# A change to a kernel

A Trainium2 kernel in raw Bass. Each change is traced through the code before it is run; then its result is given, and at the end why.

## The inputs

From the reference program:

~~~python
D_MODEL = 1024
BATCH = 1
SEQ = 256
DEPTH = 2
EPS = 1e-6
HEAD_DIM = 64
ATT_HEADS = 4
ATT_WIDTH = ATT_HEADS * HEAD_DIM
DILATED_PATTERNS = ((128, 1), (512, 4), (2048, 16))
ATT_BLOCK = 128
REL_BUCKETS = 32
REL_MAX_DISTANCE = 2048
GLA_HEADS = 4
GLA_DK = 64
GLA_DV = 128
GLA_RANK = 16
GLA_TAU = 16.0
GLA_CHUNK = 64
CONV_CH = 256
CONV_WIDTH = 3
MIX_WIDTH = ATT_WIDTH + GLA_HEADS * GLA_DV + CONV_CH
SPLIT_SIZES = (ATT_WIDTH, ATT_WIDTH, ATT_WIDTH,
               GLA_HEADS * GLA_DK, GLA_HEADS * GLA_DK,
               GLA_HEADS * GLA_DV, GLA_HEADS * GLA_DV,
               GLA_RANK,
               CONV_CH, CONV_CH, CONV_CH)
IN_COLS = 3 * ATT_WIDTH + 2 * GLA_HEADS * GLA_DK + 2 * GLA_HEADS * GLA_DV + GLA_RANK + 3 * CONV_CH
FFN_DENSE = 2816
N_EXPERTS = 8
TOP_K = 2
FFN_EXPERT = 3584
N_DENSE = (DEPTH + 1) // 2
N_MOE = DEPTH // 2
kernel_name = "hybrid_dilated_gla_shortconv_moe"
_drawn_inputs = setup_inputs
def setup_inputs(seed: int = 0) -> dict:
    key = jax.random.key(seed)
    ks = jax.random.split(key, 20)
    f32 = jnp.float32
    def nrm(k, shape, fan_in):
        return jax.random.normal(k, shape, f32) * fan_in ** -0.5
    def gain(k, shape):
        return 1.0 + 0.02 * jax.random.normal(k, shape, f32)
    return {
        "x": jax.random.normal(ks[0], (BATCH, SEQ, D_MODEL), f32),
        "w_mix_in": nrm(ks[1], (DEPTH, D_MODEL, IN_COLS), D_MODEL),
        "w_mix_out": nrm(ks[2], (DEPTH, MIX_WIDTH, D_MODEL), MIX_WIDTH),
        "g_mix": gain(ks[3], (DEPTH, D_MODEL)),
        "rel_bias": 0.2 * jax.random.normal(ks[4], (REL_BUCKETS, ATT_HEADS), f32),
        "gla_w_gate": nrm(ks[5], (DEPTH, GLA_RANK, GLA_HEADS * GLA_DK), GLA_RANK),
        "gla_b_gate": 0.1 * jax.random.normal(ks[6], (DEPTH, GLA_HEADS * GLA_DK), f32),
        "gla_g_norm": gain(ks[7], (DEPTH, GLA_DV)),
        "conv_w": nrm(ks[8], (DEPTH, CONV_WIDTH, CONV_CH), CONV_WIDTH),
        "g_ffn": gain(ks[9], (DEPTH, D_MODEL)),
        "ffn_w1": nrm(ks[10], (N_DENSE, D_MODEL, FFN_DENSE), D_MODEL),
        "ffn_w3": nrm(ks[11], (N_DENSE, D_MODEL, FFN_DENSE), D_MODEL),
        "ffn_w2": nrm(ks[12], (N_DENSE, FFN_DENSE, D_MODEL), FFN_DENSE),
        "moe_router": nrm(ks[13], (N_MOE, D_MODEL, N_EXPERTS), D_MODEL),
        "moe_w1": nrm(ks[14], (N_MOE, N_EXPERTS, D_MODEL, FFN_EXPERT), D_MODEL),
        "moe_w3": nrm(ks[15], (N_MOE, N_EXPERTS, D_MODEL, FFN_EXPERT), D_MODEL),
        "moe_w2": nrm(ks[16], (N_MOE, N_EXPERTS, FFN_EXPERT, D_MODEL), FFN_EXPERT),
        "g_final": gain(ks[17], (D_MODEL,)),
    }
def setup_inputs(seed=0):
    import zlib
    import numpy as np
    out = dict(_drawn_inputs(seed))
    spreads = {}
    factors = {}
    for name, (base, spread) in spreads.items():
        noise = np.random.default_rng([zlib.crc32(name.encode()), seed]).standard_normal(out[name].shape)
        drawn = base * np.exp(spread * noise) if base else spread * noise
        out[name] = __import__('jax').numpy.asarray(drawn.astype(out[name].dtype))
    for name, factor in factors.items():
        out[name] = (out[name] * factor).astype(out[name].dtype)
    return out
~~~

## The kernel

This version passes the check below. Parts that the changes do not touch are left out, as marked.

~~~python
from contextlib import ExitStack
import numpy as np
import concourse.bass as bass
from concourse import mybir
F32 = mybir.dt.float32
F32R = mybir.dt.float32r
I32 = mybir.dt.int32
U8 = mybir.dt.uint8
ALU = mybir.AluOpType
ACT = mybir.ActivationFunctionType
AX = mybir.AxisListType.X
ds = bass.ds
P = 128
D = 1024
SEQ = 256
NT = SEQ // P
# ... lines 17 to 24 left out
EXPERTS = 8
# ... lines 26 to 28 left out
BLOCK = 2048
LEVELS = 7
GROUPS = 3
CAP = 32 * GROUPS
SWEEPS = -(-SEQ // CAP)
QUARTER = [256, 256, 256, 128]
STEPS = len(QUARTER)
RING = 14
PER_EXPERT = 42
# ... lines 38 to 61 left out
SLOTS = 6
# ... lines 63 to 66 left out
K_COLS = K_LEV + 9 * P
# ... lines 68 to 72 left out
def raw_plan():
    slot, use, before, count, last = {}, {}, {}, [0] * SLOTS, [None] * SLOTS
# ... lines 75 to 79 left out
        use[n], last[s] = count[s], n
# ... lines 81 to 108 left out
def trunk(nc, x_in, w_mix_in, w_mix_out, g_mix, rel_bias, gla_w_gate, gla_b_gate, gla_g_norm, conv_w,
# ... lines 110 to 113 left out
    with ctx:
        at = [(nc.sbuf_base + 31) // 32 * 32]
        def place(name, cols, dt=F32, offset=None):
            size = 1 if dt == U8 else 4
            where = at[0] if offset is None else offset
            t = nc.alloc_sbuf_tensor_at(name, [P, cols], dt, offset=where)
            if offset is None:
                at[0] += (cols * size + 31) // 32 * 32
            return t
# ... lines 123 to 128 left out
        h_at = at[0]
# ... lines 130 to 133 left out
        consts = place("consts", K_COLS - 9 * P)
# ... lines 135 to 166 left out
        pT = place("pT", 1536, offset=base["qT"])
        mixed = [place(f"mixed{i}", 512, offset=base["bias0"] + 2048 * i) for i in range(3)]
        decays = [decay, place("decay_b", 512, offset=base["bias0"] + 2048 * 3)]
        log_hi = place("log_hi", 512, F32R, offset=cross_at)
        setup_sums = place("setup_sums", 9 * P, offset=base["qT"])
        go = place("go", 1024, offset=base["bias0"] + 4 * 2048)
        z_a = place("z_a", 512, offset=base["bias0"] + 4 * 2048 + 3 * 2048 + 4 * 2048)
        z_b = place("z_b", 512, offset=base["bias0"] + 4 * 2048 + 3 * 2048 + 5 * 2048)
        log_a = place("log_a", 512, offset=base["bias0"] + 4 * 2048 + 3 * 2048 + 5 * 2048)
        setup_hot = place("setup_hot", 512, offset=base["bias0"] + 4 * 2048)
        setup_rel = place("setup_rel", 8, offset=base["bias0"] + 5 * 2048)
        setup_bias = place("setup_bias", 512, offset=base["bias0"] + 4 * 2048 + 3 * 2048)
        warm = place("warm", 512, F32R, offset=base["bias0"] + 9 * 2048)
        setup_masks = place("setup_masks", LEVELS * P, I32, offset=base["bias0"] + 4 * 2048 + 3 * 2048 + 4 * 2048)
        setup_router = place("setup_router", 64, offset=base["bias0"] + 5 * 2048 + 256)
# ... lines 182 to 187 left out
        dense_end = at[0]
        at[0] = ffn_arena
        xe_all = place("xe_all", EXPERTS * KD * CAP)
        xe = place("xe", KD * CAP)
        gate_at = at[0]
        gate = [place(f"gate{i}", GROUPS * 256) for i in range(2)]
# ... lines 194 to 200 stand in the diff
        ring_at = [raw_at, raw_at + 8192, raw_at + 2 * 8192]
        ring_at += [w_at[i % 2] + 8192 * (1 + i // 2) for i in range(10)] + [w_at[0]]
        ring = [place(f"ring{i}", BLOCK, offset=ring_at[i]) for i in range(RING)]
        diag = place("diag", EXPERTS * SEQ, F32R, offset=w_at[1])
        place_rows = place("place_rows", EXPERTS * SEQ, offset=w_at[1])
        assert max(mix_end, dense_end, moe_end) <= nc.sbuf_usable_end, (mix_end, dense_end, moe_end)
        xn_hi = place("xn_hi", NT * D, F32R, offset=f_at)
        xn_lo = place("xn_lo", NT * D, F32R, offset=f_at + 4 * NT * D)
# ... lines 209 to 219 left out
        small2 = nc.alloc_sbuf_tensor_at("small2", [P, 64], F32, offset=max(mix_end, dense_end, moe_end))
        assert max(mix_end, dense_end, moe_end) + 64 * 4 + 512 + 64 <= nc.sbuf_usable_end
        gates, place1, most = small2[:, 0:16], small2[:, 16:32], small2[:, 48:49]
        most_int = nc.alloc_sbuf_tensor_at("most_int", [P, 8], I32, offset=max(mix_end, dense_end, moe_end) + 256)
        ones = nc.alloc_sbuf_tensor_at("ones", [P, P], F32, offset=max(mix_end, dense_end, moe_end) + 288)
        psum = ctx.enter_context(nc.psum_tensor("psum", [P, 8 * 512], F32))
        bank = [psum[:, 512 * i:512 * (i + 1)] for i in range(8)]
        bias_dram = nc.dram_tensor("bias_by_distance", [P, NH * 512], F32).ap()
        bias_once = nc.dram_tensor("bias_once", [NH, 512], F32).ap()
        def sem(name):
            return ctx.enter_context(nc.semaphore(name))
        raw_full = [sem(f"raw_full{i}") for i in range(SLOTS)]
        hi_ready, lo_ready, block_used = sem("hi_ready"), sem("lo_ready"), sem("block_used")
        raw_first, hi_first, lo_first = sem("raw_first"), sem("hi_first"), sem("lo_first")
        bias_spread = sem("bias_spread")
        warm_set, g_ps = sem("warm_set"), sem("g_ps")
        x_loaded = [sem(f"x_loaded{t}") for t in range(NT)]
        consts_loaded, tables_loaded, params_loaded = sem("consts_loaded"), sem("tables_loaded"), sem("params_loaded")
        hot_loaded, first_gains, gains_loaded = sem("hot_loaded"), sem("first_gains"), sem("gains_loaded")
        gate_loaded = sem("gate_loaded")
        bias_ps, bias_sb, bias_stored, bias_loaded = (sem(n) for n in ("bias_ps", "bias_sb", "bias_stored", "bias_loaded"))
        ones_set, power_set, router_split = sem("ones_set"), sem("power_set"), sem("router_split")
        masks_set, c_ps, c_sb, sums_set = sem("masks_set"), sem("c_ps"), sem("c_sb"), sem("sums_set")
        x_ready, squares, means, roots, h_ready = (sem(n) for n in ("x_ready", "squares", "means", "roots", "h_ready"))
        hT_ps, hT_hi, hT_ready = sem("hT_ps"), sem("hT_hi"), sem("hT_ready")
        q_ps, glr_ps, gq_ps, z_ps = (sem(n) for n in ("q_ps", "glr_ps", "gq_ps", "z_ps"))
        qk_sb, glr_sb, cin_sb, gqk_sb, av_sb, ln_sb = (sem(n) for n in ("qk_sb", "glr_sb", "cin_sb", "gqk_sb", "av_sb", "ln_sb"))
        log_ready, log_cast, log_split = sem("log_ready"), sem("log_cast"), sem("log_split")
        e_ps, decay_sb, level_sb, s_ps, s_sb = (sem(n) for n in ("e_ps", "decay_sb", "level_sb", "s_ps", "s_sb"))
        att_ps, logits_sb, top_sb, exp_sb, prob_ready = (sem(n) for n in ("att_ps", "logits_sb", "top_sb", "exp_sb", "prob_ready"))
        pT_ps, pT_sb, atto_ps = sem("pT_ps"), sem("pT_sb"), sem("atto_ps")
        gv_ps, gv_sb, gr_ps, gr_sb, gr_silu = (sem(n) for n in ("gv_ps", "gv_sb", "gr_ps", "gr_sb", "gr_silu"))
        conv_sb, o_ps, sq8_sb, ms8_sb, rs8_sb, go_sb, go_ps, out_ps = (
            sem(n) for n in ("conv_sb", "o_ps", "sq8_sb", "ms8_sb", "rs8_sb", "go_sb", "go_ps", "out_ps"))
        mix_hi, mix_ready = sem("mix_hi"), sem("mix_ready")
        h1_ps, h3_ps, silu_sb, g_ready, gT_ps, gT_h, gT_ready, y_ps = (
            sem(n) for n in ("h1_ps", "h3_ps", "silu_sb", "g_ready", "gT_ps", "gT_h", "gT_ready", "y_ps"))
        logit_ps, gdiff_sb, gexp_sb, chosen_sb, place_ps, place_sb, count_sb, xn_h, xn_ready = (
            sem(n) for n in ("logit_ps", "gdiff_sb", "gexp_sb", "chosen_sb", "place_ps", "place_sb", "count_sb", "xn_h", "xn_ready"))
        moe_full = [sem(f"moe_full{i}") for i in range(RING)]
        moe_used, e_silu, e_g, e_gT_ps, e_gT = (sem(n) for n in ("moe_used", "e_silu", "e_g", "e_gT_ps", "e_gT"))
# ... lines 261 to 266 stand in the diff
        stored = sem("stored")
        def ident():
            return consts[:, K_ID:K_ID + P]
        def until_now():
            return sums[:, (LEVELS + 1) * P:(LEVELS + 2) * P].bitcast(F32)
        def halves(tile_, i):
            return tile_.rearrange("p (n two h) -> p n two h", two=2, h=1 << i)
        def level_banks(n):
            o = 512 * (4, 2)[n % 2]
            return psum[:, o:o + 1024]
        def quarter(f, j, t):
            return f[:, 4 * j * SEQ:4 * (j + 1) * SEQ].rearrange("p (k s) -> p k s", k=4)[:, :, t * P:(t + 1) * P]
        def four(b):
            return b[:].rearrange("p (k s) -> p k s", k=4)
# ... lines 281 to 286 stand in the diff
        def by_group(tile_, width):
            return tile_.rearrange("p (g c) -> p g c", g=GROUPS)[:, :, 0:width]
        def gathered_into(half, k):
            o = half * 4 * KD * CAP
            return xe_all[:, o:o + 4 * KD * CAP].rearrange("p (e c) -> p e c", e=4)[:, :, k * CAP:(k + 1) * CAP]
        def gathered_from(k):
            return bank[k][:, 0:4 * CAP].rearrange("p (e c) -> p e c", e=4)
# ... lines 294 to 300 left out
        def _(sp):
            def fill(n, src, rows, cols, turn=0, per=0, uses=0):
# ... lines 303 to 305 left out
                until = None if before is None else sp.lower_val(per * turn + before + 1)
                load = sp.dma_start(dst, src)
                if until is not None:
                    load.wait_op(lo_ready, until, "sem-ge")
# ... lines 310 to 312 left out
            def mixer(l):
                b = BASE[l]
                w = ktiles(w_mix_in[l])
                for i, (c, nc_, k, nk) in enumerate(MIX_IN):
                    if l == 0 and i == 0:
                        sp.dma_start(raw[raw_slot[0]][:, 0:4 * nc_].rearrange("p (k c) -> p k c", k=4),
                                     w[:, 0:4, c:c + nc_]).then_inc(raw_first, 16)
                        sp.dma_start(raw[raw_slot[0]][:, 4 * nc_:8 * nc_].rearrange("p (k c) -> p k c", k=4),
                                     w[:, 4:8, c:c + nc_]).then_inc(raw_full[raw_slot[0]], 16)
                        continue
                    if l == 0 and i == 3:
                        sp.dma_start(setup_sums[:], consts_in[:, K_LEV:]).then_inc(tables_loaded, 16)
                        sp.dma_start(consts[:, P:], consts_in[:, P:K_LEV]).then_inc(tables_loaded, 16)
                    fill(b + i, w[:, k:k + nk, c:c + nc_], nk, nc_)
                wo = w_mix_out[l]
                for i, r in enumerate(OUT_ROWS):
                    fill(b + N_IN + i, ktiles(wo[r:r + 2 * P, :]), 2, D)
            def dense_chunk(c, turn):
                n = DENSE0 + 6 * c
                cols = ds(turn * FC + c * FC, FC)
                for i, w in enumerate((ffn_w1, ffn_w3)):
                    for k in range(2):
                        if c == 0 and i == 1 and k == 1:
                            sp.wait_ge(mix_ready, 4)
# ... lines 337 to 340 left out
            def free_slot(f, turn):
                slot = f % RING
                if f < RING and slot < RAW_FIXED:
                    sp.wait_ge(lo_ready, MOE0 - RAW_FIXED + slot + 1)
                elif f < RING:
                    sp.wait_ge(block_used, MOE0 - SLOTS + 1 + (slot - RAW_FIXED) // 2)
                return ring[slot], sp.lower_val(PER_EXPERT * turn + (f + 1))
            def load_up(f, e, turn, j, some=None):
                nk = 1 if j < STEPS - 1 else 2
                cols = 4 * QUARTER[j]
                for b in some or range(KD // nk):
                    to, until = free_slot(f + b, turn)
                    to = to[:].rearrange("p (k i c) -> p k i c", k=nk, i=2)
                    for i, w in enumerate((moe_w1, moe_w3)):
                        src = w[0].rearrange("e (k p) c -> p e k c", p=P)
                        src = src[:, ds(turn + e, 1), nk * b:nk * (b + 1), 1024 * j:1024 * j + cols]
                        sp.dma_start(to[:, :, i, :], src.rearrange("p e k c -> p (e k) c")
                                     ).wait_op(moe_used, until, "sem-ge").then_inc(moe_full[(f + b) % RING], 16)
            def load_down(f, e, turn, j):
                w = moe_w2[0].rearrange("e (k p) c -> p e k c", p=P)
                for b in range(4 if j < STEPS - 1 else 2):
                    to, until = free_slot(f + b, turn)
                    for i in range(2):
                        k = 8 * j + 2 * b + i
                        sp.dma_start(to[:, D * i:D * (i + 1)], w[:, ds(turn + e, 1), k, :].rearrange("p e c -> p (e c)")
                                     ).wait_op(moe_used, until, "sem-ge").then_inc(moe_full[(f + b) % RING], 16)
            def expert(sweep, e, turn=0, last=False):
                f = PER_SWEEP * sweep + 8 + PER_EXPERT * e
# ... lines 369 to 374 left out
                if last:
# ... lines 376 to 380 left out
            def sweep_experts(sweep):
                load_up(PER_SWEEP * sweep, 0, 0, 0)
                with sp.Fori(0, EXPERTS - 1) as e:
                    expert(sweep, 0, turn=e)
                expert(sweep, EXPERTS - 1, last=True)
            sp.dma_start(g_row[0:1, :], g_mix[0:1, :]).then_inc(first_gains, 16)
            for t in range(NT):
                sp.dma_start(x[:, t * D:(t + 1) * D], x_in[0, t * P:(t + 1) * P, :]).then_inc(x_loaded[t], 16)
            sp.dma_start(consts[:, 0:P], consts_in[:, 0:P]).then_inc(consts_loaded, 16)
# ... lines 390 to 392 left out
            with sp.Fori(0, DENSE_FULL - 3) as c:
# ... lines 394 to 397 left out
                fill(n + i, ktiles(w[0])[:, :, DENSE_FULL * FC:], KD, HALF)
            fill(n + 2, ktiles(ffn_w2[0][DENSE_FULL * FC:, :]), 2, D)
            mixer(1)
            sweep_experts(0)
            sp.wait_ge(count_sb, 1)
            count = sp.value_load(most_int[0:1, 0:1], min_val=0, max_val=SEQ)
# ... lines 404 to 409 stand in the diff
            sp.wait_ge(stored, 16 * NT)
        @block.gpsimd
        def _(pool):
            def gains(row):
                pool.dma_start(g_row[:], bass.AP(tensor=row.tensor, offset=row.offset, ap=[[0, P], [1, D]])
                               ).then_inc(gains_loaded, 16)
# ... lines 416 to 419 left out
            def bias_tiles(l):
                for i, (tile_, n) in enumerate(((bias0, P), (bias1, 2 * P))):
                    src = bass.AP(tensor=bias_dram.tensor, offset=255 - P * i, ap=[[NH * 512 - 1, P], [512, NH], [1, n]])
                    pool.dma_start(tile_[:].rearrange("p (h s) -> p h s", h=NH), src).then_inc(bias_loaded, 16)
            def root(i):
                for t in range(NT):
                    pool.wait_ge(means, 2 * i + t + 1)
                    nc.gpsimd.tensor_tensor(rs[:, t:t + 1], ms[:, t:t + 1], power[:, 0:1], ALU.pow).then_inc(roots, 1)
# ... lines 428 to 431 left out
            root(0)
# ... lines 433 to 442 left out
            pool.dma_start(bias_dram, bass.AP(tensor=bias_once.tensor, offset=bias_once.offset, ap=[[0, P], [1, NH * 512]])
# ... lines 444 to 450 left out
            pool.wait_ge(h_ready, 2)
            gains(g_ffn[0])
            head_roots(0)
            root(1)
            pool.wait_ge(h_ready, 4)
            gains(g_mix[1])
            root(2)
            pool.wait_ge(x_ready, 4)
            pool.wait_ge(ones_set, 4)
            gate_weights(1)
            bias_tiles(1)
            pool.wait_ge(h_ready, 6)
            gains(g_ffn[1])
            head_roots(1)
            root(3)
# ... lines 466 to 471 stand in the diff
                s, w = raw_slot[n], n % SLOTS
                size = block_size(n)
                act.wait_ge(raw_full[s], 16 * (per // SLOTS) * turn + 16 * raw_use[n])
                if n >= SLOTS:
                    late = 2 if n in (BASE[1] + 1, BASE[1] + 2) else 0
                    act.wait_ge(block_used, per * turn + n - SLOTS + 1 + late)
                nc.scalar.copy(whi[w][:, 0:size], raw[s][:, 0:size]).then_inc(hi_ready, 1)
            def norm_squares(i, t):
                act.wait_ge(x_ready, 2 * (i - 1) + t + 1) if i else act.wait_ge(x_loaded[t], 16)
                nc.scalar.activation(h[:, t * D:(t + 1) * D], x[:, t * D:(t + 1) * D], ACT.Square,
                                     accum_out=sq[:, t:t + 1]).then_inc(squares, 1)
            def turn_hi(i, t):
                for j in range(2):
                    act.wait_ge(hT_ps, 4 * i + 2 * t + j + 1)
                    nc.scalar.copy(quarter(f_hi, j, t), four(bank[2 * t + j])).then_inc(hT_hi, 1)
# ... lines 487 to 491 left out
            def mixer(l):
                b = BASE[l]
                act.wait_ge(gr_ps, l + 1)
                nc.scalar.copy(gr[:, 0:512], bank[4][:]).then_inc(gr_sb, 1)
                act.wait_ge(block_used, b + 1)
                nc.scalar.copy(av[:], bank[5][:]).then_inc(av_sb, 1)
                split(b + 6)
                act.wait_ge(block_used, b + 3)
                nc.scalar.copy(gr[:, 512:1024], bank[6][:]).then_inc(gr_sb, 1)
# ... lines 501 to 504 left out
                nc.scalar.copy(glr[0:RANK, :], bank[2][0:RANK, 0:256]).then_inc(glr_sb, 1)
                act.wait_ge(block_used, b + 5)
                nc.scalar.copy(cin[:], bank[3][:]).then_inc(cin_sb, 1)
# ... lines 508 to 511 left out
                nc.scalar.copy(qT[:], bank[0][:]).then_inc(qk_sb, 1)
                act.wait_ge(block_used, b + 7)
                nc.scalar.copy(kT[:], bank[1][:]).then_inc(qk_sb, 1)
# ... lines 515 to 521 left out
                nc.scalar.copy(log_hi[:], log_a[:]).then_inc(log_cast, 1)
                act.wait_ge(gv_ps, l + 1)
                nc.scalar.copy(gv[:, 0:512], bank[5][:]).then_inc(gv_sb, 1)
# ... lines 525 to 533 left out
                nc.scalar.copy(gv[:, 512:1024], bank[6][:]).then_inc(gv_sb, 1)
# ... lines 535 to 548 left out
                nc.scalar.copy(gkT[:], bank[5][:]).then_inc(gqk_sb, 1)
                for j in range(3):
                    act.wait_ge(pT_ps, 3 * l + j + 1)
                    nc.scalar.copy(pT[:, 512 * j:512 * (j + 1)], bank[j][:]).then_inc(pT_sb, 1)
# ... lines 553 to 562 left out
                nc.scalar.copy(f_hi[:, 0:512], bank[0][:]).then_inc(mix_hi, 1)
                act.wait_ge(conv_sb, l + 1)
                nc.scalar.copy(f_hi[:, 512:1024], cy[:]).then_inc(mix_hi, 1)
# ... lines 566 to 586 left out
                norm_squares(2 * l + 1, 1)
# ... lines 588 to 593 left out
            def d_gT(c, t, turn=0, width=FC):
                act.wait_ge(gT_ps, 2 * turn + 2 * c + t + 1)
                nc.scalar.copy(gT_hi[t][:, 0:width], bank[2 * t][:, 0:width]).then_inc(gT_h, 1)
            def dense_chunk(c, turn=0):
# ... lines 598 to 609 left out
                else:
# ... lines 611 to 614 left out
                    norm_squares(2, 0)
# ... lines 616 to 619 left out
                    norm_squares(2, 1)
# ... lines 621 to 624 left out
            def silu(sweep, j, p, e, turn):
                act.wait_ge(moe_used, blocks_done(sweep, p + PER_EXPERT * e, turn))
                q = QUARTER[j]
                nc.scalar.activation(by_group(gate[j % 2][:], q), banks(j)[:, :, 0:q], ACT.Silu).then_inc(e_silu, 1)
            def turned(sweep, j, e, turn):
                act.wait_ge(e_gT_ps, STEPS * turn + (STEPS * (EXPERTS * sweep + e) + j + 1))
                q = QUARTER[j]
                nc.scalar.copy(by_group(gT[:], q), banks(j)[:, :, 0:q]).then_inc(e_gT, 1)
            def expert(sweep, e, turn=0, last=False):
# ... lines 634 to 640 stand in the diff
                    for k in range(0, KD, 2):
                        act.wait_ge(xe_ps, 2 * KD * sweep + KD * half + k + 1)
                        nc.scalar.copy(gathered_into(half, k), gathered_from(k)).then_inc(xe_act, 1)
                with act.Fori(0, EXPERTS - 1) as e:
                    expert(sweep, 0, turn=e)
                expert(sweep, EXPERTS - 1, last=True)
            for t in range(NT):
                norm_squares(0, t)
            act.wait_ge(raw_first, 16)
            nc.scalar.copy(whi[0][:, 0:1024], raw[raw_slot[0]][:, 0:1024]).then_inc(hi_first, 1)
            turn_hi(0, 0)
            act.wait_ge(raw_full[raw_slot[0]], 16)
            nc.scalar.copy(whi[0][:, 1024:2048], raw[raw_slot[0]][:, 1024:2048]).then_inc(hi_ready, 1)
            turn_hi(0, 1)
            act.wait_ge(bias_ps, 1)
            nc.scalar.copy(setup_bias[0:NH, :], bank[4][0:NH, :]).then_inc(bias_sb, 1)
# ... lines 657 to 659 left out
            nc.scalar.copy(router_hi[:], setup_router[:]).then_inc(router_split, 1)
# ... lines 661 to 667 left out
            dense_chunk(DENSE_FULL - 1)
            dense_chunk(DENSE_FULL)
            mixer(1)
            act.wait_ge(logit_ps, 1)
            for t in range(NT):
                nc.scalar.copy(xn_hi[:, t * D:(t + 1) * D], h[:, t * D:(t + 1) * D]).then_inc(xn_h, 1)
# ... lines 674 to 686 stand in the diff
            def link(ins):
                step[0] += 1
                ins.then_inc(dve_step, 1)
                dve.wait_ge(dve_step, step[0])
            def split(n, turn=0, per=0):
                s, w = raw_slot[n], n % SLOTS
# ... lines 693 to 696 left out
            def rest(dst, src, hi, sem_in, value, sem_out):
                dve.wait_ge(sem_in, value)
                nc.vector.tensor_tensor(dst, src, hi.bitcast(F32), ALU.subtract).then_inc(sem_out, 1)
            def norm_row(i, t):
                dve.wait_ge(squares, 2 * i + t + 1)
                nc.vector.tensor_scalar(ms[:, t:t + 1], sq[:, t:t + 1], 1.0 / D, EPS, ALU.mult, ALU.add).then_inc(means, 1)
                dve.wait_ge(roots, 2 * i + t + 1)
                if i == 0:
                    dve.wait_ge(g_ps, 1)
# ... lines 706 to 712 stand in the diff
                for j in range(2):
                    rest(quarter(f_lo, j, t), four(bank[2 * t + j]), quarter(f_hi, j, t),
                         hT_hi, 4 * i + 2 * t + j + 1, hT_ready)
            def norm(i, t):
                norm_row(i, t)
# ... lines 718 to 720 left out
            def mixer(l):
# ... lines 722 to 730 left out
                rest(log_lo[:], log_a[:], log_hi[:], log_cast, l + 1, log_split)
# ... lines 732 to 850 left out
                for t in range(NT):
# ... lines 852 to 856 left out
                    ins.then_inc(x_ready, 1)
# ... lines 858 to 870 left out
            def dense_chunk(c, turn=0):
# ... lines 872 to 883 left out
                else:
# ... lines 885 to 888 left out
                    for t in range(NT):
# ... lines 890 to 894 left out
                        ins.then_inc(x_ready, 1)
# ... lines 896 to 905 left out
            def picks(half):
                for t in range(NT):
                    o = 4 * CAP * t
                    iota = consts[:, K_IOTA:K_IOTA + CAP].rearrange("p (e c) -> p e c", e=1).broadcast_to([P, 4, CAP])
                    at_ = place1[:, EXPERTS * t + 4 * half:EXPERTS * t + 4 * half + 4]
                    at_ = at_.rearrange("p (e c) -> p e c", c=1).broadcast_to([P, 4, CAP])
# ... lines 912 to 917 left out
            def first_rows(sweep):
                dve.wait_ge(xe_act, KD * sweep + 4)
                dve.wait_ge(xe_dve, KD * sweep + 4)
                nc.vector.tensor_copy(xe[:], xe_all[:, 0:KD * CAP]).then_inc(xe_sb, 1)
            def route():
# ... lines 923 to 952 left out
                nc.vector.tensor_copy(most_int[:, 0:1], most).then_inc(count_sb, 1)
# ... lines 954 to 957 left out
                for e in range(0, EXPERTS, 2):
                    one = ident().rearrange("p (e t c) -> p e t c", e=1, t=1).broadcast_to([P, 2, NT, P])
                    at_ = place1.rearrange("p (t e c) -> p e t c", t=NT, c=1)[:, e:e + 2].broadcast_to([P, 2, NT, P])
                    nc.vector.tensor_tensor(diag[:, SEQ * e:SEQ * (e + 2)].rearrange("p (e t c) -> p e t c", e=2, t=NT),
                                            one, at_, ALU.mult).then_inc(diag_sb, 1)
# ... lines 963 to 971 left out
                for t in range(NT):
                    o = EXPERTS * t
                    link(nc.vector.tensor_scalar(hot2[:, o:o + EXPERTS], hot2[:, o:o + EXPERTS], g2[:, t:t + 1], None,
                                                 ALU.mult))
                for t in range(NT):
                    o = EXPERTS * t
                    link(nc.vector.scalar_tensor_tensor(gates[:, o:o + EXPERTS], hot1[:, o:o + EXPERTS], g1[:, t:t + 1],
                                                        hot2[:, o:o + EXPERTS], ALU.mult, ALU.add))
                nc.vector.memset(small2[:, 54:55], 0.0).then_inc(added, 1)
            def mult(sweep, j, e, turn):
                dve.wait_ge(e_silu, STEPS * turn + (STEPS * (EXPERTS * sweep + e) + j + 1))
                q = QUARTER[j]
                hidden_ = by_group(gate[j % 2][:], q)
                nc.vector.tensor_tensor(hidden_, hidden_, banks(j)[:, :, q:2 * q], ALU.mult).then_inc(e_g, 1)
            def picks_turned(e, turn):
                if isinstance(turn, int):
                    dve.wait_ge(rows_sb, 4)
                for g in range(GROUPS):
                    ins = nc.vector.tensor_scalar(pickT[:, SEQ * g:SEQ * (g + 1)],
                                                  place_rows[:, ds(SEQ * turn + SEQ * e, SEQ)],
                                                  consts[:, K_SLOT + g:K_SLOT + g + 1], None, ALU.is_equal)
                ins.then_inc(pickT_sb, 1)
            def expert(sweep, e, turn=0, last=False):
                v = turn + (EXPERTS * sweep + e)
                mult(sweep, 0, e, turn)
                picks_turned(e, turn)
                for j in range(1, STEPS):
                    mult(sweep, j, e, turn)
                if not last:
# ... lines 1001 to 1013 stand in the diff
                if sweep:
                    link(nc.vector.tensor_scalar(place1, place1, -float(CAP), None, ALU.add))
                    slots = consts[:, K_SLOT:K_SLOT + GROUPS]
                    link(nc.vector.tensor_scalar(slots, slots, float(CAP), None, ALU.add))
                    for half in range(2):
# ... lines 1019 to 1022 left out
                with dve.Fori(0, EXPERTS - 1) as e:
                    expert(sweep, 0, turn=e)
                expert(sweep, EXPERTS - 1, last=True)
# ... lines 1026 to 1032 left out
            nc.vector.memset(small2[:, 56:57], 0.0).then_inc(moe_used, RING)
            for t in range(NT):
                norm_row(0, t)
            first = raw[raw_slot[0]]
            dve.wait_ge(hi_first, 1)
            nc.vector.tensor_tensor(wlo[0][:, 0:1024], first[:, 0:1024], whi[0][:, 0:1024].bitcast(F32),
                                    ALU.subtract).then_inc(lo_first, 1)
            dve.wait_ge(hi_ready, 1)
            nc.vector.tensor_tensor(wlo[0][:, 1024:2048], first[:, 1024:2048], whi[0][:, 1024:2048].bitcast(F32),
# ... lines 1042 to 1058 left out
            with dve.Fori(0, DENSE_FULL - 3) as c:
                dense_chunk(2, c)
            dense_chunk(DENSE_FULL - 1)
            dense_chunk(DENSE_FULL)
            dve.wait_ge(x_ready, 4)
            ones_row(1)
# ... lines 1065 to 1079 stand in the diff
            def split3(dst, a_hi, a_lo, b_hi, b_lo, start, stop):
                mm(dst, a_hi, b_hi, start=start, stop=False)
                mm(dst, a_hi, b_lo, start=False, stop=False)
                return mm(dst, a_lo, b_hi, start=False, stop=stop)
            def weights(n, k, cols, c0, c1):
                w = n % SLOTS
                return (whi[w][:, k * cols + c0:k * cols + c1], wlo[w][:, k * cols + c0:k * cols + c1])
            def rows(k, t):
                o = k * SEQ + t * P
                return f_hi[:, o:o + P], f_lo[:, o:o + P]
            def feats(k):
                return f_hi[:, k * SEQ:(k + 1) * SEQ], f_lo[:, k * SEQ:(k + 1) * SEQ]
            def turn_rows(i, t):
                pe.wait_ge(h_ready, 2 * i + t + 1)
                for k in range(KD):
                    ins = pe.transpose(bank[2 * t + k // 4][:, k % 4 * P:(k % 4 + 1) * P],
                                       h[:, t * D + k * P:t * D + (k + 1) * P], ident())
                    if k % 4 == 3:
                        ins.then_inc(hT_ps, 1)
            def by_feature(blocks, cols, outs, free=True):
                ks = [(n, k) for n, nk in blocks for k in range(nk)]
                for i, (bk, at_, c, signal) in enumerate(outs):
                    for j, (n, k) in enumerate(ks):
# ... lines 1103 to 1106 left out
                        ins = split3(bank[bk][:, at_:at_ + SEQ], w_hi, w_lo, f_h, f_l, j == 0, j == len(ks) - 1)
                        if free and i == len(outs) - 1 and k == dict(blocks)[n] - 1:
                            ins.then_inc(block_used, 1)
                    if signal is not None:
                        ins.then_inc(signal, 1)
            def by_token_parts(n, nk, cols, t, bk, at_, i):
                o = bank[bk][:, at_:at_ + cols]
                pe.wait_ge(lo_ready, n + 1)
                for k in range(nk):
# ... lines 1116 to 1118 left out
                    mm(o, rows(k, t)[0], w_hi, start=k == 0, stop=False)
                    mm(o, rows(k, t)[0], w_lo, start=False, stop=False)
                pe.wait_ge(hT_ready, 4 * i + 2 * t + 2)
                for k in range(nk):
                    ins = mm(o, rows(k, t)[1], weights(n, k, cols, 0, cols)[0], start=False, stop=k == nk - 1)
# ... lines 1124 to 1153 left out
            def first_values():
                def part(t, ks, f, w, first=False, last=False):
                    for k in ks:
                        ins = mm(bank[5][:, 256 * t:256 * (t + 1)], f[:, k * SEQ + t * P:k * SEQ + (t + 1) * P],
                                 w[:, 256 * k:256 * (k + 1)], start=first and k == 0, stop=last and k == KD - 1,
                                 skip_group_check=True)
# ... lines 1160 to 1182 left out
            def mixer(l):
# ... lines 1184 to 1269 left out
                def conv_part(out_, half):
                    n = b + 11 + half
                    pe.wait_ge(lo_ready, n + 1)
                    bk, at_ = 1, SEQ * (out_ % 2)
# ... lines 1274 to 1444 left out
            def gather(sweep):
                for half in range(2):
                    pe.wait_ge(pick_sb, 4 * sweep + 2 * half + 2)
                    for k in range(KD):
                        if half:
                            pe.wait_ge((xe_act, xe_dve)[k % 2], KD * sweep + k // 2 + 1)
                        elif k == 5:
                            pe.wait_ge(count_sb, 1)
                        o = bank[k][:, 0:4 * CAP]
                        for t in range(NT):
                            a = t * D + k * P
                            chosen_ = pick[half][:, 4 * CAP * t:4 * CAP * (t + 1)]
                            mm(o, xn_hi[:, a:a + P], chosen_, start=t == 0, stop=False)
                            ins = mm(o, xn_lo[:, a:a + P], chosen_, start=False, stop=t == NT - 1)
                        ins.then_inc(xe_ps, 1)
            def turn_places():
                pe.wait_ge(diag_sb, 1 + 4)
                for i in range(4):
                    mm(bank[3 + i], ones_r[:], diag[:, 512 * i:512 * (i + 1)], start=True, stop=True)\
                        .then_inc(rows_ps, 1)
            def arrived(f, turn):
                pe.wait_ge(moe_full[f % RING], 96 * turn + 32 * (f // RING + 1))
            def e_up(j, f, turn, rows_, some):
                q = QUARTER[j]
                nk = 1 if j < STEPS - 1 else 2
                for b in some:
                    w = ring[(f + b) % RING][:].rearrange("p (k i c) -> p k i c", k=nk, i=2)
                    arrived(f + b, turn)
                    for kk in range(nk):
                        k = nk * b + kk
                        for g in range(GROUPS):
                            for t in range(4):
                                o = 32 * t
                                ins = mm(banks(j)[o:o + 32, g, 0:2 * q].rearrange("p (i c) -> p i c", i=2),
                                         rows_[:, k * CAP + 32 * g:k * CAP + 32 * (g + 1)],
                                         w[:, kk, :, q * t:q * (t + 1)], start=k == 0, stop=k == KD - 1)
                    ins.then_inc(moe_used, 1)
            def e_turn(sweep, j, e, turn):
                pe.wait_ge(e_g, STEPS * turn + (STEPS * (EXPERTS * sweep + e) + j + 1))
                for g in range(GROUPS):
                    for b in range(QUARTER[j] // P):
                        ins = pe.transpose(banks(j)[:, g, b * P:(b + 1) * P],
                                           gate[j % 2][:, 256 * g + b * P:256 * g + (b + 1) * P], ident())
                ins.then_inc(e_gT_ps, 1)
            def e_down(sweep, j, f, e, turn):
                pe.wait_ge(e_gT, STEPS * turn + (STEPS * (EXPERTS * sweep + e) + j + 1))
                nb = QUARTER[j] // P
                for n in range(4 * nb):
                    t, b = n // nb, n % nb
                    w = ring[(f + n // 2) % RING]
                    if n % 2 == 0:
                        arrived(f + n // 2, turn)
                    for g in range(GROUPS):
                        a = 256 * g + b * P + 32 * t
                        for q in range(4):
                            o = 1024 * (n % 2) + 256 * q
                            ins = mm(bank[6 + g // 2][32 * q:32 * (q + 1), 256 * (g % 2):256 * (g % 2 + 1)],
                                     gT[:, a:a + 32], w[:, o:o + 256], start=j == 0 and n == 0 and g != 1,
# ... lines 1503 to 1520 stand in the diff
                pe.wait_ge(added, v + 1)
                e_up(1, f, turn, xe, range(0, 4))
                e_turn(sweep, 0, e, turn)
                e_up(1, f, turn, xe, range(4, 8))
                e_down(sweep, 0, f + 8, e, turn)
                e_up(2, f + 12, turn, xe, range(0, 4))
                e_turn(sweep, 1, e, turn)
                e_up(2, f + 12, turn, xe, range(4, 8))
                e_down(sweep, 1, f + 20, e, turn)
                e_up(3, f + 24, turn, xe, range(0, 2))
                e_turn(sweep, 2, e, turn)
                e_up(3, f + 24, turn, xe, range(2, 4))
# ... lines 1533 to 1546 stand in the diff
                f = PER_SWEEP * sweep
                pe.wait_ge(xe_act, KD * sweep + 4 + 2)
                pe.wait_ge(xe_dve, KD * sweep + 4 + 1)
                e_up(0, f, 0, xe_all, range(0, 4))
                pe.wait_ge(xe_act, KD * (sweep + 1))
                pe.wait_ge(xe_dve, KD * (sweep + 1))
# ... lines 1553 to 1556 left out
                pe.wait_ge(xe_sb, EXPERTS * sweep + 1)
                if sweep == 0:
                    for e in range(EXPERTS - 1):
                        expert(sweep, e)
                else:
                    with pe.Fori(0, EXPERTS - 1) as e:
                        expert(sweep, 0, turn=e)
                expert(sweep, EXPERTS - 1, last=True)
# ... lines 1565 to 1578 left out
            for t in range(NT):
# ... lines 1580 to 1583 left out
                for k in range(KD):
                    if k % 4 == 0:
                        pe.wait_ge(hT_hi, 12 + 2 * t + k // 4 + 1)
                    mm(o, rows(k, t)[0], router_hi[:, 8 * k:8 * k + 8], start=k == 0, stop=False)
                    mm(o, rows(k, t)[0], router_lo[:, 8 * k:8 * k + 8], start=False, stop=False)
                pe.wait_ge(hT_ready, 12 + 2 * t + 2)
                for k in range(KD):
                    ins = mm(o, rows(k, t)[1], router_hi[:, 8 * k:8 * k + 8], start=False, stop=k == KD - 1)
# ... lines 1592 to 1599 left out
            mm(bank[5][:, 16:24], ones[:], chosen[:, 8:16], start=False, stop=True).then_inc(place_ps, 1)
# ... lines 1601 to 1603 left out
            pe.wait_ge(count_sb, 1)
            count = pe.value_load(most_int[0:1, 0:1], min_val=0, max_val=SEQ)
# ... lines 1606 to 1631 left out
~~~

## The check

Each version is built for the chip and then run in the instruction-level simulator with its race detector on. The run must end, and the outputs must be finite and agree with the reference within bounds. A version can fail by a data race, a semaphore race, a deadlock, NaN or inf, wrong values, a read of memory that it has not written, or a refusal by the build. The simulator fills memory that was never written with NaN and refuses most reads of bytes that still belong to an earlier tile.

## Change 1, to the kernel above

~~~diff
--- before.py
+++ after.py
@@ -194,7 +194,7 @@
         pick = [place(f"pick{i}", NT * 4 * CAP, F32R, offset=gate_at + i * 4 * NT * 4 * CAP) for i in range(2)]
         gT = place("gT", GROUPS * 256)
         y_hi = place("y_hi", GROUPS * 256, F32R)
-        y_lo = place("y_lo", GROUPS * 256, F32R, offset=h_at)
+        y_lo = place("y_lo", GROUPS * 256, F32R, offset=h_at + 4 * D)
         pickT = place("pickT", GROUPS * SEQ, F32R)
         ones_r = place("ones_r", P, F32R)
         moe_end = at[0]
@@ -261,6 +261,7 @@
         pick_sb, xe_ps, xe_act, xe_dve, xe_sb, pickT_sb = (
             sem(n) for n in ("pick_sb", "xe_ps", "xe_act", "xe_dve", "xe_sb", "pickT_sb"))
         diag_sb, rows_ps, rows_sb = sem("diag_sb"), sem("rows_ps"), sem("rows_sb")
+        down_end, last_back = sem("down_end"), sem("last_back")
         y_sb, y_split, back_ps, added = (sem(n) for n in ("y_sb", "y_split", "back_ps", "added"))
         rel_set = sem("rel_set")
         act_step, dve_step = sem("act_step"), sem("dve_step")
@@ -281,6 +282,8 @@
         block = ctx.enter_context(nc.Block())
         def blocks_done(sweep, p, turn=0):
             return PER_EXPERT * turn + (RING + PER_SWEEP * sweep + 2 * 4 + p + 1)
+        def y_count(sweep, e, turn=0):
+            return turn + ((EXPERTS + 1) * sweep + e)
         def banks(j):
             o = 3 * 512 * (j % 2)
             return psum[:, o:o + 3 * 512].rearrange("p (g c) -> p g c", g=GROUPS)
@@ -404,6 +407,7 @@
             with sp.If(count > CAP):
                 for sweep in range(1, SWEEPS):
                     sweep_experts(sweep)
+                sp.wait_ge(h_ready, 12)
             for t in range(NT):
                 sp.wait_ge(h_ready, 8 + t + 1)
                 sp.dma_start(out[0, t * P:(t + 1) * P, :], h[:, t * D:(t + 1) * D]).then_inc(stored, 16)
@@ -466,6 +470,10 @@
             pool.wait_ge(h_ready, 8)
             gains(g_final)
             root(4)
+            pool.wait_ge(count_sb, 1)
+            count = pool.value_load(most_int[0:1, 0:1], min_val=0, max_val=SEQ)
+            with pool.If(count > CAP):
+                root(5)
         @block.scalar
         def _(act):
             def split(n, turn=0, per=0):
@@ -634,7 +642,13 @@
                 for j, p in enumerate((-1, 7, 19, 27)):
                     silu(sweep, j, p, e, turn)
                     turned(sweep, j, e, turn)
-                act.wait_ge(moe_used, blocks_done(sweep, PER_EXPERT * e + (33 if last else 37), turn))
+                if last:
+                    act.wait_ge(down_end, sweep + 1)
+                    nc.scalar.copy(y_hi[:, 0:512], bank[6]).then_inc(y_sb, 1)
+                    act.wait_ge(moe_used, blocks_done(sweep, PER_EXPERT * e + 33))
+                    nc.scalar.copy(y_hi[:, 512:768], bank[7][:, 0:256]).then_inc(y_sb, 1)
+                    return
+                act.wait_ge(moe_used, blocks_done(sweep, PER_EXPERT * e + 37, turn))
                 nc.scalar.copy(y_hi[:], psum[:, 6 * 512:6 * 512 + GROUPS * 256]).then_inc(y_sb, 1)
             def sweep_experts(sweep):
                 for half in range(2):
@@ -674,13 +688,15 @@
             act.wait_ge(gdiff_sb, 1)
             nc.scalar.activation(gexp, gdiff, ACT.Exp).then_inc(gexp_sb, 1)
             sweep_experts(0)
+            for t in range(NT):
+                norm_squares(4, t)
             act.wait_ge(count_sb, 1)
             count = act.value_load(most_int[0:1, 0:1], min_val=0, max_val=SEQ)
             with act.If(count > CAP):
                 for sweep in range(1, SWEEPS):
                     sweep_experts(sweep)
-            for t in range(NT):
-                norm_squares(4, t)
+                for t in range(NT):
+                    norm_squares(5, t)
         @block.vector
         def _(dve):
             step = [0]
@@ -706,7 +722,7 @@
                     nc.vector.scalar_tensor_tensor(h[:, t * D:(t + 1) * D], psum[:, 6 * 512:8 * 512], rs[:, t:t + 1],
                                                    x[:, t * D:(t + 1) * D], ALU.mult, ALU.mult).then_inc(h_ready, 1)
                     return
-                dve.wait_ge(gains_loaded, 16 * i)
+                dve.wait_ge(gains_loaded, 16 * min(i, 4))
                 nc.vector.scalar_tensor_tensor(h[:, t * D:(t + 1) * D], x[:, t * D:(t + 1) * D], rs[:, t:t + 1],
                                                g_row[:], ALU.mult, ALU.mult).then_inc(h_ready, 1)
             def turn_lo(i, t):
@@ -1001,13 +1017,27 @@
                     dve.wait_ge(moe_used, blocks_done(sweep, PER_EXPERT * e + 27, turn))
                     n = KD * CAP
                     nc.vector.tensor_copy(xe[:], xe_all[:, ds(n * turn + n * (e + 1), n)]).then_inc(xe_sb, 1)
-                rest(y_lo[:], psum[:, 6 * 512:6 * 512 + GROUPS * 256], y_hi[:], y_sb, v + 1, y_split)
-                dve.wait_ge(back_ps, v + 1)
-                for t in range(NT):
-                    back = psum[:, 3 * 512:7 * 512].rearrange("p (q c) -> p q c", q=4)[:, :, 256 * t:256 * (t + 1)]
+                if last:
+                    rest(y_lo[:, 0:512], bank[6], y_hi[:, 0:512], y_sb, y_count(sweep, e) + 1, y_split)
+                    rest(y_lo[:, 512:768], bank[7][:, 0:256], y_hi[:, 512:768], y_sb, y_count(sweep, e) + 2, y_split)
+                else:
+                    rest(y_lo[:], psum[:, 6 * 512:6 * 512 + GROUPS * 256], y_hi[:],
+                         y_sb, y_count(sweep, e, turn) + 1, y_split)
+                if not last:
+                    dve.wait_ge(back_ps, turn + ((EXPERTS - 1) * sweep + e + 1))
+                for t in range(NT):
+                    if last:
+                        dve.wait_ge(last_back, NT * sweep + t + 1)
+                        back = psum[:, 2048 * t:2048 * (t + 1)].rearrange("p (q c) -> p q c", q=4)[:, :, 0:256]
+                    else:
+                        back = psum[:, 3 * 512:7 * 512].rearrange("p (q c) -> p q c", q=4)[:, :, 256 * t:256 * (t + 1)]
                     old = x[:, t * D:(t + 1) * D].rearrange("p (q c) -> p q c", q=4)
                     ins = nc.vector.scalar_tensor_tensor(old, back, gates[:, ds(turn + (e + EXPERTS * t), 1)], old,
                                                          ALU.mult, ALU.add)
+                    if last and sweep in (0, SWEEPS - 1):
+                        ins.then_inc(x_ready, 1)
+                if last and sweep in (0, SWEEPS - 1):
+                    return
                 ins.then_inc(added, 1)
                 dve.wait_ge(added, v + 2)
             def sweep_experts(sweep):
@@ -1065,15 +1095,18 @@
             mixer(1)
             route()
             sweep_experts(0)
+            for t in range(NT):
+                norm_row(4, t)
             dve.wait_ge(count_sb, 1)
             count = dve.value_load(most_int[0:1, 0:1], min_val=0, max_val=SEQ)
             with dve.If(count > CAP):
+                dve.wait_ge(x_ready, 8)
+                dve.wait_ge(h_ready, 10)
+                nc.vector.memset(small2[:, 55:56], 0.0).then_inc(added, 1)
                 for sweep in range(1, SWEEPS):
                     sweep_experts(sweep)
-            for t in range(NT):
-                nc.vector.tensor_copy(small2[:, 52 + t:53 + t], x[:, t * D:t * D + 1]).then_inc(x_ready, 1)
-            for t in range(NT):
-                norm_row(4, t)
+                for t in range(NT):
+                    norm_row(5, t)
         @block.tensor
         def _(pe):
             mm = nc.tensor.matmul
@@ -1503,18 +1536,49 @@
                                      stop=j == STEPS - 1 and n == 4 * nb - 1, skip_group_check=True)
                     if n % 2:
                         ins.then_inc(moe_used, 1)
-            def scatter(v):
-                pe.wait_ge(y_split, v + 1)
+            def last_down(sweep, f, e):
+                j = STEPS - 1
+                pe.wait_ge(e_gT, STEPS * EXPERTS * sweep + STEPS * e + j + 1)
+                tiles = 4 * QUARTER[j] // P
+                for b in range(tiles // 2):
+                    arrived(f + b, 0)
+                for g in range(GROUPS):
+                    for n in range(tiles):
+                        w = ring[(f + n // 2) % RING]
+                        t, b = n // (QUARTER[j] // P), n % (QUARTER[j] // P)
+                        a = 256 * g + b * P + 32 * t
+                        stationary = gT[:, a:a + 32]
+                        for q in range(4):
+                            o = 1024 * (n % 2) + 256 * q
+                            ins = mm(bank[6 + g // 2][32 * q:32 * (q + 1), 256 * (g % 2):256 * (g % 2 + 1)],
+                                     stationary, w[:, o:o + 256], start=False, stop=n == tiles - 1,
+                                     skip_group_check=True)
+                        if g == GROUPS - 1 and n % 2:
+                            ins.then_inc(moe_used, 1)
+                    if g == 1:
+                        ins.then_inc(down_end, 1)
+            def back(t, g, first, at_):
+                for part in (y_hi, y_lo):
+                    for q in range(4):
+                        a = SEQ * g + t * P
+                        ins = mm(bank[first + q][:, at_:at_ + 256], pickT[32 * q:32 * (q + 1), a:a + P],
+                                 part[32 * q:32 * (q + 1), 256 * g:256 * (g + 1)], start=g == 0 and part is y_hi,
+                                 stop=g == GROUPS - 1 and part is y_lo)
+                return ins
+            def scatter(sweep, e, turn, v):
+                pe.wait_ge(y_split, y_count(sweep, e, turn) + 1)
                 pe.wait_ge(pickT_sb, v + 1)
                 for t in range(NT):
                     for g in range(GROUPS):
-                        for part in (y_hi, y_lo):
-                            for q in range(4):
-                                a = SEQ * g + t * P
-                                ins = mm(bank[3 + q][:, 256 * t:256 * (t + 1)], pickT[32 * q:32 * (q + 1), a:a + P],
-                                         part[32 * q:32 * (q + 1), 256 * g:256 * (g + 1)],
-                                         start=g == 0 and part is y_hi, stop=g == GROUPS - 1 and part is y_lo)
+                        ins = back(t, g, 3, 256 * t)
                 ins.then_inc(back_ps, 1)
+            def last_scatter(sweep):
+                pe.wait_ge(pickT_sb, EXPERTS * (sweep + 1))
+                for t in range(NT):
+                    for g in range(GROUPS):
+                        pe.wait_ge(y_split, y_count(sweep, EXPERTS - 1) + g // 2 + 1)
+                        ins = back(t, g, 4 * t, 0)
+                    ins.then_inc(last_back, 1)
             def expert(sweep, e, turn=0, last=False):
                 v = turn + (EXPERTS * sweep + e)
                 f = PER_SWEEP * sweep + 8 + PER_EXPERT * e
@@ -1533,14 +1597,14 @@
                 e_down(sweep, 2, f + 28, e, turn)
                 e_turn(sweep, 3, e, turn)
                 if last:
-                    e_down(sweep, 3, f + 32, e, turn)
-                    scatter(v)
+                    last_down(sweep, f + 32, e)
+                    last_scatter(sweep)
                 else:
                     pe.wait_ge(xe_sb, v + 2)
                     e_up(0, f + 32, turn, xe, range(0, 4))
                     e_down(sweep, 3, f + 36, e, turn)
                     e_up(0, f + 34, turn, xe, range(4, 6))
-                    scatter(v)
+                    scatter(sweep, e, turn, v)
                     e_up(0, f + 34, turn, xe, range(6, 8))
             def sweep_experts(sweep):
                 gather(sweep)
~~~

### Trace

1. Hunks, in order.
 - `y_lo` moves from `h_at` to `h_at + 4 * D`.
 - `down_end` and `last_back` are added, and `y_count` counts nine per sweep.
 - SP gains `wait_ge(h_ready, 12)` in the If.
 - Pool gains a `value_load`, an If and `root(5)`.
 - ACT's last expert copies bank 6, then 256 columns of bank 7.
 - ACT runs `norm_squares(4, t)` before its If and `norm_squares(5, t)` inside it.
 - `norm_row` caps its gains wait at 64.
 - DVE's last expert uses two `rest` calls, `last_back`, banks 0-7 and `x_ready`. The old `tensor_copy` signals go, and `norm_row(4)` is placed before the If and `norm_row(5)` inside it.
 - PE gets `last_down`, `back`, `scatter` and `last_scatter`.

2. `y_lo` bytes: 3 * 256 * 4 = 3072, so it covers `h_at + 4096` to `h_at + 7168`. With `h` of 2 * 1024 fp32 at `h_at` (its placing line is left out), that is inside row 1 of `h`. Can ACT's Square into `h` row 0 hit it while PE still reads `y_lo` for t = 1? Row 0 is bytes 0 to 4096, so they are disjoint. Row 1 needs `x_ready` 8, given by the DVE add that waited for `last_back` 2, which follows every PE read of `y_lo`. The first `y_lo` write of sweep 0 needs the old readers of `h` row 1 gone. Those include the `xn_hi` copy and the split; gather reads the split's outputs, and PE reaches expert 0's down product only after gather.

3. `y_sb` and `y_split`. Sweep 0: experts 0 to 6 give 1 to 7, and the last gives 8 and 9. DVE waits 8 and 9 (`y_count(0, 7)` = 7, plus 1 and 2). Sweep 1 expert 0 waits 9 + 0 + 1 = 10, a middle expert 3 waits 13, and the last waits 17 and 18. PE's last scatter waits `y_split` 8 for g = 0 and 1, and 9 for g = 2. `y_lo[:, 0:512]` is exactly groups 0 and 1. The counts close.

4. `back_ps` counts only non-last experts: 1 to 7 in sweep 0, and 8 for sweep 1 expert 0, which equals 7 * 1 + 0 + 1. `last_back` gives 1, 2, then 3, 4, then 5, 6, matching `NT * sweep + t + 1`. `down_end` gives 1, 2, 3, matching `sweep + 1`.

5. `added`. Route gives 1 and experts 0 to 6 bring it to 8. PE's expert 7 waits v + 1 = 8. The last expert returns without an increment. In the If, the memset makes 9; PE's v = 8 waits 9. Sweep 1 adds eight, giving 17, and sweep 2 starts with v = 16 waiting for 17. `SWEEPS` is 3, so sweep 2 returns through `x_ready`. No deadlock here.

6. `last_down`. `tiles` = 4 * 128 / 128 = 4, and ring blocks are f + 0 and f + 1. Is `moe_used` given before all readers of a block finish? The increment sits at g = 2, n = 1 and n = 3. Groups 0 and 1 come earlier, and the Trainium skill's TensorE page says matmuls complete in program order. Two increments match the old count, so p = 33 still holds. `down_end` sits on g = 1, n = 3, a matmul with no other increment.

7. Accumulation. Every matmul in `last_down` has `start=False`. The starts were at j = 0, n = 0, g = 0 (bank 6) and g = 2 (bank 7). Can group 0's `stop` at n = 3 spoil group 1's following matmuls in bank 6? The Trainium skill's PSUM page says last_mm has no observable effect, and `skip_group_check=True` is given. Each (g, q) still sums all its tiles.

8. Bank use at the end. ACT reads bank 6 after `down_end`, while PE writes bank 7 for g = 2: different banks. ACT reads bank 7 after `moe_used` 33. DVE's first `rest` reads bank 6 while ACT reads bank 7. Its second reads bank 7 after `y_sb` 9. Meanwhile PE's t = 0 scatter writes banks 0-3. Are those free? Bank 3 belongs to `banks(3)` (3-5), whose turned copy ACT finished before e_gT j = 3, awaited by `last_down`. Banks 0-2 closed with e_gT j = 2.

9. t = 1 writes banks 4-7. Could DVE still read bank 6 or 7? PE waited for `y_split` 9 at t = 0, g = 2, after both DVE reads, and DVE followed ACT's two copies. DVE then reads banks 0-3 for t = 0 while PE fills 4-7. The view `psum[:, 2048 * t:...]` with 0:256 per 512 matches `bank[4 * t + q][:, 0:256]`. Within the last scatter row tile q always goes to its own bank, so no two row tiles share a bank there.

10. Rewrites of `y_hi`: ACT's last copy follows `down_end`, which follows scatter 6 on PE. `y_lo`'s last write follows DVE's wait on `back_ps` 7. `pickT` for the last expert is written after the same wait, and PE waits `pickT_sb` 8.

11. Norm 4. `x_ready` is 6 beforehand (two mixers and the dense layer), and ACT waits 7 and 8; the new signals are the adds themselves. Squares give 9 and 10, Pool's `root(4)` waits means 9 and 10, and DVE waits roots 9 and 10 and gains 64. DVE reads x after ACT, which itself waited on the x write. `h` row t is overwritten after the Square into it, through `squares`. Without the If taken, SP stores on `h_ready` 9 and 10.

12. Taken branch. Does gather in sweep 1 overwrite banks that DVE still reads? PE waits `pick_sb` 6, produced after DVE's waits `x_ready` 8 and `h_ready` 10. `y_lo` overwrites `h` row 1 with no store pending, since SP waits for 12 first. Norm 5: `x_ready` 9 and 10, squares 11 and 12, means 11 and 12, roots 11 and 12, `h_ready` 12; gains wait min(5, 4) * 16 = 64, so no missing load. `sq`, `ms` and `rs` are reused only after norm 4's readers finished. Pool loads the count after `count_sb` from route, so its branch agrees with the other engines.

13. Operand legality: ACT and DVE read PSUM with one PSUM tensor each, and write fp32-size SBUF. Pool touches SBUF only. `bank[6]` is already an access pattern, as in `mm(bank[3 + i], ...)`. Two extra semaphores are small beside the 256 on the core, of which some are reserved.

14. Weighing. No count is left short and no bank is met by two engines at once. The riskiest access is the t = 1 scatter into banks 6 and 7, which still held the product y; the g = 2 wait on `y_split` closes it. The overlap of `y_lo` with `h` is closed by the half-row offset and `x_ready` 8. The unseen placing line of `h` leaves some doubt. The forecast is a pass.

Verdict before the run: it passes the check (chance of passing: 88 in 100).

### Result

The version passed the check. It also gave the right result on a Trainium2 chip.

## Why change 1 passed

A near version failed with a data race:

~~~text
PsumBankConflict: PSUM bank conflict (core 0): DVE READ(psum) and the earlier PE WRITE(psum) both use PSUM bank 3, partitions 0-31, and nothing orders them: the earlier instruction is PE instruction #3461 and engine DVE is only synchronized with PE instructions through #3440.
Prior Instruction I-7358 :  PE Matmult out=[dt.float32@psum_set+1792:[[4096, 128], [1, 256]]] in=[dt.float32r@y_lo_130_set+512:[[768, 32], [1, 256]], dt.float32r@pickT_131_set+640:[[768, 32], [1, 128]]] start_tensor_calc=False stop_tensor_calc=True tile_size=(32, 128) tile_position=(0, 0) 
[cut]
~~~

From that version to this one (the hunks that bear on the fault; 2 others are left out):

~~~diff
--- before.py
+++ after.py
@@ -262,5 +262,5 @@
             sem(n) for n in ("pick_sb", "xe_ps", "xe_act", "xe_dve", "xe_sb", "pickT_sb"))
         diag_sb, rows_ps, rows_sb = sem("diag_sb"), sem("rows_ps"), sem("rows_sb")
-        down_end = sem("down_end")
+        down_end, last_back = sem("down_end"), sem("last_back")
         y_sb, y_split, back_ps, added = (sem(n) for n in ("y_sb", "y_split", "back_ps", "added"))
         rel_set = sem("rel_set")
@@ -1019,14 +1019,17 @@
                     nc.vector.tensor_copy(xe[:], xe_all[:, ds(n * turn + n * (e + 1), n)]).then_inc(xe_sb, 1)
                 if last:
-                    for g in range(GROUPS):
-                        o = 256 * g
-                        rest(y_lo[:, o:o + 256], psum[:, 6 * 512 + o:6 * 512 + o + 256], y_hi[:, o:o + 256],
-                             y_sb, y_count(sweep, e) + g + 1, y_split)
+                    rest(y_lo[:, 0:512], bank[6], y_hi[:, 0:512], y_sb, y_count(sweep, e) + 1, y_split)
+                    rest(y_lo[:, 512:768], bank[7][:, 0:256], y_hi[:, 512:768], y_sb, y_count(sweep, e) + 2, y_split)
                 else:
                     rest(y_lo[:], psum[:, 6 * 512:6 * 512 + GROUPS * 256], y_hi[:],
                          y_sb, y_count(sweep, e, turn) + 1, y_split)
-                for t in range(NT):
-                    dve.wait_ge(back_ps, 2 * turn + (2 * (EXPERTS * sweep + e) + t + 1))
-                    back = psum[:, 3 * 512:7 * 512].rearrange("p (q c) -> p q c", q=4)[:, :, 256 * t:256 * (t + 1)]
+                if not last:
+                    dve.wait_ge(back_ps, turn + ((EXPERTS - 1) * sweep + e + 1))
+                for t in range(NT):
+                    if last:
+                        dve.wait_ge(last_back, NT * sweep + t + 1)
+                        back = psum[:, 2048 * t:2048 * (t + 1)].rearrange("p (q c) -> p q c", q=4)[:, :, 0:256]
+                    else:
+                        back = psum[:, 3 * 512:7 * 512].rearrange("p (q c) -> p q c", q=4)[:, :, 256 * t:256 * (t + 1)]
                     old = x[:, t * D:(t + 1) * D].rearrange("p (q c) -> p q c", q=4)
                     ins = nc.vector.scalar_tensor_tensor(old, back, gates[:, ds(turn + (e + EXPERTS * t), 1)], old,
@@ -1553,14 +1556,13 @@
                         if g == GROUPS - 1 and n % 2:
                             ins.then_inc(moe_used, 1)
-                    if g < GROUPS - 1:
+                    if g == 1:
                         ins.then_inc(down_end, 1)
-                mm(bank[0][:, 0:8], ident(), consts[:, 0:8], start=True, stop=True).then_inc(down_end, 1)
-            def back(t, g, start):
+            def back(t, g, first, at_):
                 for part in (y_hi, y_lo):
                     for q in range(4):
                         a = SEQ * g + t * P
-                        ins = mm(bank[3 + q][:, 256 * t:256 * (t + 1)], pickT[32 * q:32 * (q + 1), a:a + P],
-                                 part[32 * q:32 * (q + 1), 256 * g:256 * (g + 1)], start=start and part is y_hi,
-                                 stop=g == GROUPS - 1 and part is y_lo, skip_group_check=True)
+                        ins = mm(bank[first + q][:, at_:at_ + 256], pickT[32 * q:32 * (q + 1), a:a + P],
+                                 part[32 * q:32 * (q + 1), 256 * g:256 * (g + 1)], start=g == 0 and part is y_hi,
+                                 stop=g == GROUPS - 1 and part is y_lo)
                 return ins
             def scatter(sweep, e, turn, v):
@@ -1569,14 +1571,13 @@
                 for t in range(NT):
                     for g in range(GROUPS):
-                        ins = back(t, g, g == 0)
-                    ins.then_inc(back_ps, 1)
-            def scatter_by_group(sweep):
+                        ins = back(t, g, 3, 256 * t)
+                ins.then_inc(back_ps, 1)
+            def last_scatter(sweep):
                 pe.wait_ge(pickT_sb, EXPERTS * (sweep + 1))
-                for g in range(GROUPS):
-                    pe.wait_ge(y_split, y_count(sweep, EXPERTS - 1) + g + 1)
-                    for t in range(NT):
-                        ins = back(t, g, g == 0 and t == 0)
-                        if g == GROUPS - 1:
-                            ins.then_inc(back_ps, 1)
+                for t in range(NT):
+                    for g in range(GROUPS):
+                        pe.wait_ge(y_split, y_count(sweep, EXPERTS - 1) + g // 2 + 1)
+                        ins = back(t, g, 4 * t, 0)
+                    ins.then_inc(last_back, 1)
             def expert(sweep, e, turn=0, last=False):
                 v = turn + (EXPERTS * sweep + e)
@@ -1598,5 +1599,5 @@
                 if last:
                     last_down(sweep, f + 32, e)
-                    scatter_by_group(sweep)
+                    last_scatter(sweep)
                 else:
                     pe.wait_ge(xe_sb, v + 2)
~~~

The easiest break is token group 0's scatter result being read by DVE while PE writes group 1 into the same PSUM bank. The PSUM page gives the rule: two engines on one bank and 32-partition quadrant collide even at disjoint columns.

The near version signalled `back_ps` after each `t`, and DVE read columns 0:256 of banks 3-6 on the first signal. The named PE write is `psum+1792`, which is bank 3 column 256, so t = 1. Its operands `pickT+640` and `y_lo+512` give g = 2, low part, q = 0. PE #3461 is 21 after #3440. In the ordinary scatter's 24 matmuls per `t` that is exactly this matmul, so the pair likely lies there. In `scatter_by_group` it would be the fifth after the signal.

Here the ordinary scatter sends one `back_ps` after both groups, as the starting kernel did. The last expert keeps early reading safely: `back(t, g, 4 * t, 0)` puts t = 0 in banks 0-3 and t = 1 in banks 4-7, and DVE waits `last_back` before `psum[:, 2048 * t:2048 * (t + 1)]`. The old product in banks 6 and 7 is guarded by the `y_split` wait at g = 2 of t = 0.

The trace in hindsight. The forecast was right. Step 9 decided it: DVE reads banks 0-3 while PE fills 4-7, after `y_split` 9. Step 4 counted the ordinary experts' `back_ps` as 1 to 7 but did not say why one signal for both groups matters; the near run shows that. Step 14's "half-row offset" is false: `4 * D` is 4096 bytes, a whole row of 1024 fp32 values. Its reasoning stands, since step 2 used row 1. Step 2 rested on the left-out placing line of `h` and on the unseen split; the pass settles those doubts for the inputs run. Whether those inputs entered the `count > CAP` branch is not shown, so what steps 3, 4, 5 and 12 say of sweeps 1 and 2 rests on the code.

To carry over. When a signal is moved so that a reader starts after part of a PSUM result, check that the producer's remaining writes go to other banks or quadrants, since disjoint columns of one bank do not protect.
